# A change to a kernel

A Trainium2 kernel in raw Bass. Each change is traced through the code before it is run; then its result is given, and at the end why.

## The inputs

From the reference program:

~~~python
D_MODEL = 1024
BATCH = 1
SEQ = 1024
DEPTH = 1
CHUNK = 64
D_MIX = D_MODEL
D_CONV = D_MIX // 2
CONV_GROUPS = 8
CONV_WIDTH = 31
HEAD_DIM = 64
N_HEADS = (D_MIX - D_CONV) // HEAD_DIM
N_KV = 2
GROUP = N_HEADS // N_KV
WINDOW = 128
WINDOW_CHUNKS = WINDOW // CHUNK
IN_COLS = 2 * D_CONV + N_HEADS * HEAD_DIM + 2 * N_KV * HEAD_DIM
N_EXPERTS = 32
TOP_K = 4
D_FF = D_MODEL
SWIGLU_LIMIT = 7.0
SWIGLU_ALPHA = 1.702
EXPERT_BLOCK = 128
EPS = 1e-5
kernel_name = "hybrid_conformer_swa_sink_moe_block"
_drawn_inputs = setup_inputs
def setup_inputs(seed: int = 0) -> dict:
    key = jax.random.key(seed)
    ks = jax.random.split(key, 20)
    f32 = jnp.float32
    nrm = lambda k, shape, s: jax.random.normal(k, shape, f32) * s
    return {
        "x": nrm(ks[0], (BATCH, SEQ, D_MODEL), 1.0),
        "norm1_g": 1.0 + nrm(ks[1], (D_MODEL,), 0.02),
        "w_in": nrm(ks[2], (D_MODEL, IN_COLS), D_MODEL ** -0.5),
        "conv_w": nrm(ks[3], (CONV_WIDTH, D_CONV), CONV_WIDTH ** -0.5),
        "conv_b": nrm(ks[4], (D_CONV,), 0.02),
        "conv_ln_g": 1.0 + nrm(ks[5], (D_CONV,), 0.02),
        "conv_ln_b": nrm(ks[6], (D_CONV,), 0.02),
        "q_norm_g": 1.0 + nrm(ks[7], (HEAD_DIM,), 0.02),
        "k_norm_g": 1.0 + nrm(ks[8], (HEAD_DIM,), 0.02),
        "sinks": nrm(ks[9], (N_HEADS,), 1.0),
        "w_out": nrm(ks[10], (D_MIX, D_MODEL), D_MIX ** -0.5),
        "norm2_g": 1.0 + nrm(ks[11], (D_MODEL,), 0.02),
        "router_w": nrm(ks[12], (D_MODEL, N_EXPERTS), D_MODEL ** -0.5),
        "router_b": nrm(ks[13], (N_EXPERTS,), 0.01),
        "w1": nrm(ks[14], (N_EXPERTS, D_MODEL, 2 * D_FF), D_MODEL ** -0.5),
        "b1": nrm(ks[15], (N_EXPERTS, 2 * D_FF), 0.02),
        "w2": nrm(ks[16], (N_EXPERTS, D_FF, D_MODEL), D_FF ** -0.5),
        "b2": nrm(ks[17], (N_EXPERTS, D_MODEL), 0.02),
    }
def setup_inputs(seed=0):
    import zlib
    import numpy as np
    out = dict(_drawn_inputs(seed))
    spreads = {}
    factors = {'q_norm_g': 6.055, 'k_norm_g': 3.577, 'sinks': 4.121, 'b1': 5.498, 'b2': 6.289}
    for name, (base, spread) in spreads.items():
        noise = np.random.default_rng([zlib.crc32(name.encode()), seed]).standard_normal(out[name].shape)
        drawn = base * np.exp(spread * noise) if base else spread * noise
        out[name] = __import__('jax').numpy.asarray(drawn.astype(out[name].dtype))
    for name, factor in factors.items():
        out[name] = (out[name] * factor).astype(out[name].dtype)
    return out
~~~

## The kernel

This version passes the check below. Parts that the changes do not touch are left out, as marked.

~~~python
from contextlib import ExitStack
import numpy as np
import concourse.bass as bass
from concourse import mybir
P = 128
SEQ, D = 1024, 1024
NT = SEQ // P
KD = D // P
D_CONV, WIDTH = 512, 31
CT = D_CONV // P
PAD = WIDTH - 1
HD, NH, NKV = 64, 8, 2
# ... lines 13 to 16 left out
NE, TOPK, FF = 32, 4, 1024
MT = FF // P
SLOTS = 256
WIDTHS = [128, 136, 144, 152, 176, 192, 256]
TQ = 64
QMAX = NE + SEQ * TOPK // SLOTS
# ... lines 23 to 26 left out
def hybrid_block(nc, x, norm1_g, w_in, conv_w, conv_b, conv_ln_g, conv_ln_b, q_norm_g, k_norm_g, sinks,
                 w_out, norm2_g, router_w, router_b, w1, b1, w2, b2, out):
    f32, bf16, i32, u32 = mybir.dt.float32, mybir.dt.bfloat16, mybir.dt.int32, mybir.dt.uint32
    ALU, ACT, AX = mybir.AluOpType, mybir.ActivationFunctionType, mybir.AxisListType
# ... lines 31 to 34 left out
    with ExitStack() as ctx:
        ctx.enter_context(nc.allow_non_contiguous_dma(reason="small constants"))
        def sb(name, shape, dt=f32):
            return ctx.enter_context(nc.sbuf_tensor(name, shape, dt))
# ... lines 39 to 53 left out
        xT = part(96, KD, SLOTS)
        act = part(104, MT, SLOTS)
        yT = part(112, KD, SLOTS)
        g1 = part(120, 2, SLOTS)
        sg = part(122, 2, SLOTS)
        l1 = part(124, 2, SLOTS)
        tt = part(126, 2, SLOTS)
# ... lines 61 to 68 left out
        S = part(9.5, NH, WIN)
        prob = part(15.5, NH, SLOTS)
# ... lines 71 to 95 left out
        ident = sb("ident", [P, P])
        ones_f = sb("ones_f", [P, P])
# ... lines 98 to 100 left out
        iota_s = sb("iota_s", [P, SLOTS], bf16)
        iota_e = sb("iota_e", [P, NE])
        tokcode = sb("tokcode", [P, NT, 2], bf16)
        tokid = sb("tokid", [P, NT])
        qcol = sb("qcol", [P, 1])
        cols = sb("cols", [P, 32 + CT * WIDTH])
        b1T = sb("b1T", [P, NE * 2 * MT])
        rw = sb("rw", [P, KD, NE])
        sink = sb("sink", [P, NH])
        rb = sb("rb", [P, NE])
        mhalf = sb("mhalf", [P, 16])
        ss = sb("ss", [P, 3, 16])
        rs = sb("rs", [P, 3, 16])
        mx = sb("mx", [P, NH])
        nmx = sb("nmx", [P, NH])
        sd = sb("sd", [P, NH])
        es = sb("es", [P, NH])
        den = sb("den", [P, NH])
        rden = sb("rden", [P, NH])
        lg = sb("lg", [P, NE])
        lgT = sb("lgT", [P, P])
        fold = sb("fold", [P, NE])
        top8 = sb("top8", [P, 8])
        ix8 = sb("ix8", [P, 8], u32)
        ixf = sb("ixf", [P, 8])
        mk = sb("mk", [P, 2, NE])
        eg = sb("eg", [P, NE])
        gg = sb("gg", [P, NE])
        gs = sb("gs", [P, 4])
        Mb = sb("Mb", [P, NT, NE], bf16)
        Mf = sb("Mf", [P, NT, NE])
        pos = sb("pos", [P, NT, NE])
        nE = sb("nE", [P, NE])
# ... lines 134 to 146 stand in the diff
        idf = sb("idf", [P, 4])
        idx_next = sb("idx_next", [P, 2], i32)
        first_rows = sb("first_rows", [2, 2], i32)
        idx_cur = sb("idx_cur", [P, 2], i32)
        gate_cur = sb("gate_cur", [P, 2])
        lnv = sb("lnv", [P, 2, NT // 2])
        lnr = sb("lnr", [P, 2, NT // 2])
        b1c = sb("b1c", [P, 2 * MT])
        G1, G2, CB, LG, LB, QG, KG, CW = 0, 8, 16, 20, 24, 28, 29, 32
        def col(c):
            return cols[:, c:c + 1]
        bank = [ctx.enter_context(nc.psum_tensor(f"bank{b}", [P, HALF], f32)) for b in range(8)]
        x_in = [sem(f"x_in{t}") for t in range(NT)]
        wcv_in, wqkv_in, wo_in = [sem(f"wcv_in{i}") for i in range(2)], sem("wqkv_in"), sem("wo_in")
        first_tap, gate_mm, val_mm, rden_ready, s_clear = (
            sem(n) for n in ("first_tap", "gate_mm", "val_mm", "rden_ready", "s_clear"))
        rows_in, small_in = sem("rows_in"), sem("small_in")
        xh_in = [sem(f"xh_in{i}") for i in range(2)]
        b2_in, ident_ready, consts = sem("b2_in"), sem("ident_ready"), sem("consts")
        cols_mm, cols_done, b1_mm, b1_done = sem("cols_mm"), sem("cols_done"), sem("b1_mm"), sem("b1_done")
        xsq, xss, xrs, u_ready = sem("xsq"), sem("xss"), sem("xrs"), sem("u_ready")
        ut_mm, ut_act, ut_dve = sem("ut_mm"), sem("ut_act"), sem("ut_dve")
        glu_mm, glu_ev, z_ready = sem("glu_mm"), sem("glu_ev"), sem("z_ready")
        q_mm, kv_mm, q_ev, kv_ev = sem("q_mm"), sem("kv_mm"), sem("q_ev"), sem("kv_ev")
        hss, hrs, qn_ready = sem("hss"), sem("hrs"), sem("qn_ready")
        qt_mm, qt_ev, s_mm, s_ev = sem("qt_mm"), sem("qt_ev"), sem("s_mm"), sem("s_ev")
        m_ready, e_ready, p_ready = sem("m_ready"), sem("e_ready"), sem("p_ready")
        pt_mm, pt_ev, o_mm, o_ev = sem("pt_mm"), sem("pt_ev"), sem("o_mm"), sem("o_ev")
        conv_done, mean_mm, cen_done, csq_done, var_mm = (sem(n) for n in (
            "conv_done", "mean_mm", "cen_done", "csq_done", "var_mm"))
        lvar, lrs, ln_mm, cn_done, mix_ready = (sem(n) for n in ("lvar", "lrs", "ln_mm", "cn_done", "mix_ready"))
        wo_mm, h_half, h_ready, h_sq, h_rs, v_ready = (sem(n) for n in (
            "wo_mm", "h_half", "h_ready", "h_sq", "h_rs", "v_ready"))
        vt_mm, vt_ev, lg_mm, lg_neg, eg_ready, gate_ready, mask_ready, lt_mm, lt_ev, fold_ready = (
            sem(n) for n in ("vt_mm", "vt_ev", "lg_mm", "lg_neg", "eg_ready", "gate_ready", "mask_ready", "lt_mm", "lt_ev",
                             "fold_ready"))
# ... lines 183 to 185 left out
        rank_mm, diag_ready, tab_mm, tab_ready = (sem(n) for n in ("rank_mm", "diag_ready", "tab_mm", "tab_ready"))
# ... lines 187 to 196 left out
        dve_own, act_own, pool_own, dve_loop = sem("dve_own"), sem("act_own"), sem("pool_own"), sem("dve_loop")
# ... lines 198 to 222 left out
        def load_b2(sp, e):
            src = b2[e:e + 1, :] if isinstance(e, int) else b2[ds(e, 1), :]
            sp.dma_start(b2_rows, src.to_broadcast([P, D])).then_inc(b2_in, 16)
        @block.sync
        def _(sp):
# ... lines 228 to 240 left out
            for i, (lo, n) in enumerate(((0, P), (P, D_CONV - P))):
# ... lines 242 to 275 left out
            sp.wait_ge(tab_ready, 1)
            n_pass = sp.value_load(tabI[0:1, 3 * TQ:3 * TQ + 1], min_val=NE, max_val=QMAX)
            with sp.Fori(1, n_pass) as q:
                e = sp.value_load(tabI[0:1, ds(q, 1)], min_val=0, max_val=NE - 1)
# ... lines 280 to 298 left out
                                        in_offset=bass.IndirectOffsetOnAxis(ap=idx_next[:, h:h + 1], axis=0)
                                        ).then_inc(gath_in[h], 16)
        def add_rows(pool, h, rows):
            n = rows.shape[0]
            pool.indirect_dma_start(out=out2, out_offset=bass.IndirectOffsetOnAxis(ap=idx_cur[0:n, h:h + 1], axis=0),
                                    in_=rows, in_offset=None, compute_op=ALU.add).then_inc(added[h], 16)
        @block.gpsimd
        def _(pool):
            own = [0]
            def link(ins):
                own[0] += 1
                ins.then_inc(pool_own, 1)
                pool.wait_ge(pool_own, own[0])
            def rsqrt_mean(dst, src, n, done):
                w = src.shape[-1]
                link(pool.tensor_scalar(src, src, 1.0 / n, EPS, ALU.mult, ALU.add))
                pool.tensor_tensor(dst, src, mhalf[:, 0:w], ALU.pow).then_inc(done, 1)
            link(pool.memset(ident[:], 0.0))
            link(pool.affine_select(out=ident[:], in_=ident[:], compare_op=ALU.not_equal, fill=1.0, base=0,
                                    pattern=[[-1, P]], channel_multiplier=1))
            pool.sem_inc(ident_ready, 1)
            link(pool.memset(mhalf[:, 0:16], -0.5))
            link(pool.memset(zT[:, :, 0:PAD], 0.0))
            for t in range(NT):
                pool.wait_ge(xss, t + 1)
                rsqrt_mean(rs[:, 0, t:t + 1], ss[:, 0, t:t + 1], D, xrs)
            link(pool.memset(ones_f[:], 1.0))
            link(pool.memset(ones_ln[:], 1.0 / D_CONV))
            link(pool.memset(ones_b[:], 1.0))
            link(pool.affine_select(out=tri_b[:], in_=ones_b[:], compare_op=ALU.is_gt, fill=0.0, base=0,
                                    pattern=[[1, P]], channel_multiplier=-1))
            link(pool.memset(kT[:, 0:CHUNK], 0.0))
            link(pool.memset(prob, 0.0))
# ... lines 332 to 342 stand in the diff
                pool.wait_ge(glu_ev, 2 * (i + 1))
                c, h = divmod(i, 2)
                pool.tensor_tensor(zT[:, c, PAD + h * HALF:PAD + (h + 1) * HALF], sigb[:, i % 2, :],
                                   valb[:, i % 2, :], ALU.mult).then_inc(z_ready, 1)
            def qk_rsqrt(s):
                pool.wait_ge(hss, s + 1)
                if s >= 1:
                    pool.wait_ge(qn_ready, s)
                rsqrt_mean(rs[:, 1, 0:10], ss[:, 1, 0:10], HD, hrs)
            pool.wait_ge(b1_mm, 1)
            pool.memset(S, NEG).then_inc(s_clear, 1)
            for i in range(EARLY):
                glu(i)
            qk_rsqrt(0)
            for s in ATTN:
                if s + 1 < NT:
                    qk_rsqrt(s + 1)
                if unit_of(s) is not None:
                    glu(unit_of(s))
            for h in range(2):
                pool.wait_ge(lvar, h + 1)
                pool.tensor_tensor(lnr[:, h, :], lnv[:, h, :], mhalf[:, 0:NT // 2], ALU.pow).then_inc(lrs, 1)
            for t in range(NT):
                pool.wait_ge(h_sq, t + 1)
                rsqrt_mean(rs[:, 2, t:t + 1], ss[:, 2, t:t + 1], D, h_rs)
            for i in range(2):
                pool.wait_ge(row_out[i], 16 * (NT // 2))
            gather(pool, 1)
            for i in range(4):
                pool.wait_ge(h_out[i], 16 * (NT // 4))
            link(pool.memset(zeros, 0.0))
            for i in range(2):
                pool.indirect_dma_start(out=out2, out_offset=bass.IndirectOffsetOnAxis(ap=first_rows[:, i:i + 1], axis=0),
                                        in_=zeros, in_offset=None, compute_op=ALU.add).then_inc(added[i], 16)
            pool.wait_ge(tab_ready, 1)
            n_pass = pool.value_load(tabI[0:1, 3 * TQ:3 * TQ + 1], min_val=NE, max_val=QMAX)
            with pool.Fori(0, n_pass) as q:
                over = pool.value_load(tabI[0:1, ds(q + TQ, 1)])
# ... lines 381 to 394 left out
        def act_pass(a, q, over):
# ... lines 396 to 401 left out
            def take_yT(d):
                a.wait_ge(y_mm, q8 + d + 1)
                a.activation(yT[:, d, :], bank[2 + d % 2][:, 0:SLOTS], ACT.Copy).then_inc(yT_ev, 1)
# ... lines 405 to 435 left out
        def _(a):
            own = [0]
            def link(ins):
                own[0] += 1
                ins.then_inc(act_own, 1)
                a.wait_ge(act_own, own[0])
            def rows(v, n):
                return v.rearrange("(r c) -> r c", r=n)
            small = [(rows_b1, b1.rearrange("e (m c) -> (e m) c", c=P).rearrange("(g r) c -> r g c", r=P)),
                     (rw[:], router_w.rearrange("(k p) e -> p k e", p=P)),
                     (sink[:], rows(sinks, 1).to_broadcast([P, NH])),
                     (rb[:], rows(router_b, 1).to_broadcast([P, NE]))]
# ... lines 448 to 603 left out
            def gate_exp(t):
                a.wait_ge(lg_neg, t + 1)
                a.activation(eg[:], lg[:], ACT.Exp, bias=gs[:, 0:1]).then_inc(eg_ready, 1)
# ... lines 607 to 631 left out
            for i in range(4):
                a.wait_ge(xt_mm, i + 1)
                for k in (2 * i, 2 * i + 1):
                    last = a.activation(xT[:, k, :], bank[6 + i % 2][:, (k % 2) * SLOTS:(k % 2 + 1) * SLOTS], ACT.Copy,
# ... lines 636 to 638 left out
            a.wait_ge(tab_ready, 1)
            n_pass = a.value_load(tabI[0:1, 3 * TQ:3 * TQ + 1], min_val=NE, max_val=QMAX)
            with a.Fori(0, n_pass) as q:
                over = a.value_load(tabI[0:1, ds(q + 64, 1)])
                act_pass(a, q, over)
        OWN = 32
        def dve_pass(v, q, e, e_next, prep, one_hots, take_idx, take_xT):
            q8 = v.snap(q * 8)
            q32 = v.snap(q * OWN)
            own = [0]
            def link(ins):
                own[0] += 1
                ins.then_inc(dve_loop, 1)
                v.wait_ge(dve_loop, q32 + own[0])
            link(v.tensor_copy(b1c[:], b1T[:, ds(e * (2 * MT), 2 * MT)]))
            def hidden_a(m):
# ... lines 655 to 658 left out
                v.tensor_scalar(g1[:, r, :], bank[r][:, 0:SLOTS], b1c[:, m:m + 1], LIMIT, ALU.add, ALU.min
                                ).then_inc(g1_ready, 1)
                v.tensor_scalar(l1[:, r, :], bank[r][:, SLOTS:], b1c[:, MT + m:MT + m + 1], LIMIT + 1.0,
                                ALU.add, ALU.min).then_inc(hid_free, 1)
            def hidden_b(m):
                r = m % 2
                v.wait_ge(sg_ready, q8 + m + 1)
                own[0] += 1
                v.tensor_tensor(tt[:, r, :], g1[:, r, :], sg[:, r, :], ALU.mult).then_inc(dve_loop, 1)
                v.wait_ge(dve_loop, q32 + own[0])
                v.sem_inc(sg_free, 1)
                v.scalar_tensor_tensor(act[:, m, :], l1[:, r, :], 1.0 - LIMIT, tt[:, r, :], ALU.max, ALU.mult
# ... lines 671 to 698 left out
            v.sem_inc(dve_loop, OWN - own[0])
            v.wait_ge(b2_in, q * 16 + 16)
            for b in range(2):
                if b == 1:
                    take_xT(q4, 3)
                v.wait_ge(yt_ev, q * 2 + b + 1)
                for h in range(2):
                    y = ytok[:, h, b * HALF:(b + 1) * HALF]
                    last = v.scalar_tensor_tensor(y, b2_rows[:, b * HALF:(b + 1) * HALF], gate_cur[:, h:h + 1], y,
                                                  ALU.mult, ALU.add)
            last.then_inc(y_ready, 1)
        @block.vector
        def _(v):
            own = [0]
            def link(ins):
                own[0] += 1
                ins.then_inc(dve_own, 1)
                v.wait_ge(dve_own, own[0])
            v.wait_ge(cols_mm, 1)
            v.tensor_copy(cols[:, 0:30], bank[4][:, 0:30])
            v.tensor_copy(cols[:, CW:CW + CT * WIDTH], bank[4][:, CW:CW + CT * WIDTH]).then_inc(cols_done, 1)
            def norm_x(t):
                v.wait_ge(xrs, t + 1)
                v.tensor_scalar(xin[:, t, :], xin[:, t, :], rs[:, 0, t:t + 1], None, ALU.mult).then_inc(u_ready, 1)
            def take_uT(g):
                h, k = divmod(g, KD)
                v.wait_ge(ut_mm, g + 1)
                v.tensor_scalar(uT[:, k, h * HALF:(h + 1) * HALF], bank[7][:], col(G1 + k), None, ALU.mult
                                ).then_inc(ut_dve, 1)
            for t in range(5):
                norm_x(t)
            v.wait_ge(cols_done, 1)
            for t in range(5, NT):
                take_uT(2 * t - 9)
                norm_x(t)
            for g in range(7, 2 * KD, 2):
# ... lines 735 to 744 stand in the diff
            v.wait_ge(b1_mm, 1)
            link(v.tensor_copy(b1T[:], bank[5][:]))
            b1v = b1T[:].rearrange("p (e s) -> p e s", e=NE)
            v.tensor_scalar_add(b1v[:, :, MT:], b1v[:, :, MT:], 1.0).then_inc(b1_done, 1)
            SPLIT = 16
            taps = [(0, 0, 1, j) for j in range(1, 1 + SPLIT)]
            taps += [(0, 0, 2, j) for j in range(1 + SPLIT, WIDTH)]
            taps += [(0, 1, 2, j) for j in range(1, 1 + SPLIT)]
            for c in range(1, CT):
                for h in range(2):
                    taps += [(c, h, h + 1, j) for j in range(1, WIDTH)]
            def tap(c, lo, hi, j):
                v.wait_ge(first_tap, 2 * c + hi)
                lo, n = lo * HALF, (hi - lo) * HALF
                out_ = cT[:, c, lo:lo + n]
                link(v.scalar_tensor_tensor(out_, zT[:, c, lo + j:lo + j + n], col(CW + c * WIDTH + j), out_,
                                            ALU.mult, ALU.add))
                if c == CT - 1 and j == WIDTH - 1:
                    v.sem_inc(conv_done, 1)
            def some_taps(n, blocks):
                halves = 0
                while taps and halves < 2 * n and 2 * taps[0][0] + taps[0][2] <= blocks:
                    halves += taps[0][2] - taps[0][1]
                    tap(*taps.pop(0))
            def norm_qk(s, blocks):
                v.wait_ge(q_ev, s + 1)
                v.tensor_reduce(ss[:, 1, 0:10], sq.rearrange("p (h d) -> p h d", d=HD), AX.X, ALU.add
                                ).then_inc(hss, 1)
                some_taps(2.5, blocks)
                v.wait_ge(hrs, s + 1)
                if s >= 1:
                    v.wait_ge(qt_mm, s)
                r = rs[:, 1, 0:10]
                v.tensor_tensor(qn[:, 0:GROUP], qs[:, 0:HALF].rearrange("p (g j d) -> p j g d", g=NKV, j=GROUP),
                                r[:, 0:NH].rearrange("p (g j) -> p j g", g=NKV).unsqueeze(3)
                                .to_broadcast([P, GROUP, NKV, HD]), ALU.mult)
                v.tensor_tensor(qn[:, GROUP], qs[:, HALF:HALF + P].rearrange("p (g d) -> p g d", g=NKV),
                                r[:, NH:10].unsqueeze(2).to_broadcast([P, NKV, HD]), ALU.mult).then_inc(qn_ready, 1)
            def softmax_a(s):
                v.wait_ge(s_ev, 4 * s + 4)
                link(v.tensor_reduce(mx[:], S, AX.X, ALU.max))
                link(v.tensor_tensor(mx[:], mx[:], sink[:], ALU.max))
                v.tensor_scalar_mul(nmx[:], mx[:], -1.0)
                v.tensor_tensor(sd[:], sink[:], mx[:], ALU.subtract).then_inc(m_ready, 1)
            def softmax_b(s):
                v.wait_ge(e_ready, s + 1)
                link(v.tensor_tensor(den[:], den[:], es[:], ALU.add))
                v.reciprocal(rden[:], den[:]).then_inc(rden_ready, 1)
            def center(h):
                v.wait_ge(mean_mm, h + 1)
                for c in range(CT):
                    t_ = cT[:, c, h * HALF:(h + 1) * HALF]
                    v.tensor_tensor(t_, t_, bank[5][:], ALU.subtract).then_inc(cen_done, 1)
# ... lines 798 to 800 left out
            def rescale(h):
                v.wait_ge(ln_mm, h + 1)
                v.wait_ge(cen_done, CT * (h + 1))
                for c in range(CT):
                    t_ = cT[:, c, h * HALF:(h + 1) * HALF]
                    v.tensor_tensor(t_, t_, bank[4][:], ALU.mult).then_inc(cn_done, 1)
# ... lines 807 to 834 left out
            def residual(t):
# ... lines 836 to 838 left out
                for b in range(2):
                    v.wait_ge(wo_mm, 2 * t + b + 1)
                    v.tensor_tensor(hb[:, t % 4, b * HALF:(b + 1) * HALF], bank[mixed_bank(t) + b][:],
                                    xh[:, t % 2, b * HALF:(b + 1) * HALF], ALU.add).then_inc(h_ready if b else h_half, 1)
            def norm_v(t):
# ... lines 844 to 846 left out
                v.tensor_scalar(vrow[:, t % 2, 0:D], hb[:, t % 4, :], rs[:, 2, t:t + 1], None, ALU.mult)
            def route(t):
                v.wait_ge(lg_mm, t + 1)
                v.wait_ge(h_rs, t + 1)
                link(v.scalar_tensor_tensor(lg[:], bank[6][:, P:P + NE], rs[:, 2, t:t + 1], rb[:], ALU.mult, ALU.add))
                link(v.max(top8[:], lg[:]))
                v.tensor_scalar_mul(gs[:, 0:1], top8[:, 0:1], -1.0).then_inc(lg_neg, 1)
                link(v.max_index(ix8[:], top8[:], lg[:]))
                link(v.tensor_copy(ixf[:], ix8[:]))
                link(v.tensor_scalar(mk[:, 0, :], iota_e[:], ixf[:, 0:1], None, ALU.is_equal))
                for k in range(1, TOPK):
                    dst = Mf[:, t, :] if k == TOPK - 1 else mk[:, k % 2, :]
                    link(v.scalar_tensor_tensor(dst, iota_e[:], ixf[:, k:k + 1], mk[:, (k - 1) % 2, :],
                                                ALU.is_equal, ALU.add))
                v.tensor_copy(Mb[:, t, :], Mf[:, t, :]).then_inc(mask_ready, 1)
                v.wait_ge(eg_ready, t + 1)
                link(v.tensor_tensor(gg[:], eg[:], Mf[:, t, :], ALU.mult))
                link(v.tensor_reduce(gs[:, 1:2], gg[:], AX.X, ALU.add))
                link(v.reciprocal(gs[:, 2:3], gs[:, 1:2]))
                v.tensor_scalar(vrow[:, t % 2, D:ROW], gg[:], gs[:, 2:3], None, ALU.mult).then_inc(gate_ready, 1)
            for t in range(NT + 1):
                if t < NT:
                    residual(t)
                    if t == 0:
                        deviation(1)
                        softmax_b(NT - 1)
                        rescale(1)
                    if t < NT - 1:
                        norm_v(t)
                if 1 <= t <= NT:
                    route(t - 1)
            v.wait_ge(rank_mm, 1)
            pos_mm = bank[0][:, 0:NT * NE].rearrange("p (t e) -> p t e", e=NE)
            link(v.tensor_copy(nE[:], bank[0][:, NT * NE:NT * NE + NE]))
            link(v.scalar_tensor_tensor(rka[:, :, 0], tokid[:], nE[:, 0:1], pos_mm[:, :, 0], ALU.add, ALU.subtract))
            link(v.tensor_tensor(rkd[:, :, 0], pos_mm[:, :, 0], rka[:, :, 0], ALU.subtract))
            link(v.tensor_tensor(rkd[:, :, 0], rkd[:, :, 0], Mf[:, :, 0], ALU.mult))
            link(v.tensor_tensor(r8[:], rka[:, :, 0], rkd[:, :, 0], ALU.add))
            def prep(ranks, base):
                return v.tensor_scalar(r8[:], ranks, base, None, ALU.subtract)
            def one_hots():
                for t in range(NT):
                    last = v.tensor_scalar(onehot[:, t, :], iota_s[:], r8[:, t:t + 1], None, ALU.is_equal)
                last.then_inc(oh_ready, 1)
            one_hots()
            v.tensor_copy(pos[:], pos_mm)
            def take_idx():
                halves = idf[:].rearrange("p (h c) -> p c h", c=2)
                return v.tensor_copy(idf[:], bank[6][:, 0:4]), lambda: v.scalar_tensor_tensor(
                    idx_next[:], halves[:, 0], float(P), halves[:, 1], ALU.mult, ALU.add)
            v.wait_ge(idx_mm, 1)
# ... lines 898 to 959 stand in the diff
                    last = v.tensor_scalar(xT[:, k, :], bank[6][:, (k % 2) * SLOTS:(k % 2 + 1) * SLOTS],
                                           col(G2 + k), None, ALU.mult)
                last.then_inc(xt_ev, 1)
            v.sem_inc(hid_free, 2)
            v.sem_inc(sg_free, 2)
            link(v.tensor_tensor(rka[:], tokid[:].unsqueeze(2).to_broadcast([P, NT, NE]), pos[:], ALU.subtract))
            link(v.tensor_tensor(rka[:], rka[:], nE[:].unsqueeze(1).to_broadcast([P, NT, NE]), ALU.add))
            link(v.tensor_tensor(rkd[:], pos[:], rka[:], ALU.subtract))
            link(v.tensor_tensor(rkd[:], rkd[:], Mf[:], ALU.mult))
            link(v.tensor_tensor(rank[:], rka[:], rkd[:], ALU.add))
            for i in range(4):
                v.wait_ge(h_out[i], 16 * (NT // 4))
            v.wait_ge(tab_ready, 1)
            n_pass = v.value_load(tabI[0:1, 3 * TQ:3 * TQ + 1], min_val=NE, max_val=QMAX)
            with v.Fori(0, n_pass) as q:
                e = v.value_load(tabI[0:1, ds(q, 1)])
                e_next = v.value_load(tabI[0:1, ds(q + 1, 1)])
                dve_pass(v, q, e, e_next, prep, one_hots, take_idx, take_xT)
        def pe_pass(pe, q, n, halves, slots_to_tokens, trans_x):
            mm = pe.matmul
            q2, q4, q8 = pe.snap(q * 2), pe.snap(q * 4 + 4), pe.snap(q * 8)
            q16, q32 = pe.snap(q * 16 + 16), pe.snap(q * 32 + 32)
            for m in range(MT):
                if m % 4 == 0:
                    pe.wait_ge(w1_in[m // 4], q32)
                pe.wait_ge(hid_free, q8 + m + 1)
                for side in range(2):
                    lo = side * FF + m * P
                    for k in range(KD):
                        if m == 0 and side == 0 and k % 2 == 0:
                            pe.wait_ge(xt_ev, q4 - 3 + k // 2)
                        last = mm(bank[m % 2][:, side * SLOTS:side * SLOTS + n],
# ... lines 992 to 996 left out
            def down(d, ms):
# ... lines 998 to 1001 left out
                for m in ms:
                    if d == 0 or (d == 1 and m == MT - 1):
                        pe.wait_ge(act_ready, q8 + m + 1)
                    last = mm(bank[2 + d % 2][:, 0:n],
# ... lines 1006 to 1009 left out
            def trans_y(d):
# ... lines 1011 to 1016 left out
                pe.transpose(bank[4 + d // 4][:, c:c + P], yT[:, d, 0:P], ident[:])
                last = pe.transpose(bank[7][:, c:c + P], yT[:, d, P:], ident[:])
                if d % 4 == 3:
                    last.then_inc(yt_mm, 1)
            def down_rows(b, ms):
# ... lines 1022 to 1024 left out
                for m in ms:
                    if b == 0:
                        pe.wait_ge(act_ready, q8 + m + 1)
                    last = mm(bank[4 + b][:], act[:, m, 0:P], w2_sb[:, m, b * HALF:(b + 1) * HALF],
# ... lines 1029 to 1070 left out
        def _(pe):
            mm = pe.matmul
            pe.wait_ge(ident_ready, 1)
            pe.wait_ge(rows_in, 16 * N_ROWS)
            pe.transpose(bank[4][:, 0:30], rows30[0:30, :], ident[0:30, 0:30])
            for c in range(CT):
                last = pe.transpose(bank[4][:, CW + c * WIDTH:CW + (c + 1) * WIDTH], rows_cw[0:WIDTH, c * P:(c + 1) * P],
                                    ident[0:WIDTH, 0:WIDTH])
            last.then_inc(cols_mm, 1)
            def trans_u(h):
                pe.wait_ge(u_ready, 4 * (h + 1))
                for g in range(h * KD, (h + 1) * KD):
                    if g >= 2:
                        pe.wait_ge(ut_act if g % 2 == 0 else ut_dve, g // 2)
                    for t in range(4):
                        last = pe.transpose(bank[6 + g % 2][:, t * P:(t + 1) * P],
                                            xin[:, 4 * h + t, (g % KD) * P:(g % KD + 1) * P], ident[:])
                    last.then_inc(ut_mm, 1)
            def gated(i, side, dst):
                c, h = divmod(i, 2)
                lo = side * D_CONV + c * P
                for k in range(KD):
                    last = mm(dst[:], w_cv[:, k, lo:lo + P], uT[:, k, h * HALF:(h + 1) * HALF],
                              start=k == 0, stop=k == KD - 1)
                return last
            for i in range(EARLY):
# ... lines 1097 to 1099 left out
                else:
                    pe.wait_ge(small_in, 16 * N_SMALL)
                    for g in range(4):
                        last = pe.transpose(bank[5][:, g * P:(g + 1) * P], rows_b1[:, g, :], ident[:])
# ... lines 1104 to 1117 left out
            def proj_q(s):
# ... lines 1119 to 1123 left out
                for k in range(KD):
                    last = mm(bank[4][:], uT[:, k, s * P:(s + 1) * P], w_qkv[:, k, 0:HALF], start=k == 0,
                              stop=k == KD - 1)
                last.then_inc(q_mm, 1)
            def proj_kv(s):
# ... lines 1129 to 1133 left out
                for k in range(KD):
                    last = mm(bank[5][:, 0:2 * P], uT[:, k, s * P:(s + 1) * P], w_qkv[:, k, HALF:QKV], start=k == 0,
                              stop=k == KD - 1)
                last.then_inc(kv_mm, 1)
            def trans_q(s):
# ... lines 1139 to 1142 left out
                for j in range(GROUP):
                    pe.transpose(bank[6][:, j * P:(j + 1) * P], flat[:, j, :], ident[:])
                if s >= 1 and unit_of(s - 1) is not None:
                    pe.wait_ge(glu_ev, 2 * unit_of(s - 1) + 2)
                pe.transpose(bank[7][:, 0:P], flat[:, GROUP, :], ident[:]).then_inc(qt_mm, 1)
            def scores(s):
# ... lines 1149 to 1151 left out
                for b in range(4):
# ... lines 1153 to 1156 left out
                    for h in (2 * b, 2 * b + 1):
                        g, j = divmod(h, GROUP)
                        last = mm(bank[b][:, (h % 2) * WIN:(h % 2 + 1) * WIN], qT[g * HD:(g + 1) * HD, j, :],
                                  kT[g * HD:(g + 1) * HD, s * P:s * P + WIN], start=True, stop=True)
                    last.then_inc(s_mm, 1)
            def trans_p(s):
                pe.wait_ge(p_ready, s + 1)
                for g in range(NKV):
                    for j in range(GROUP):
                        last = pe.transpose(bank[g][:, j * P:(j + 1) * P], prob[:, g * GROUP + j, P:2 * P], ident[:])
# ... lines 1167 to 1171 left out
                for h in range(NH):
                    last = pe.transpose(bank[older_bank(s)][:, h * CHUNK:(h + 1) * CHUNK], prob[0:CHUNK, h, 0:P],
                                        ident[0:CHUNK, 0:CHUNK])
                last.then_inc(pt_mm, 1)
            def weigh_v(s):
                pe.wait_ge(pt_ev, 3 * s + 3)
                for g in range(NKV):
                    o = bank[o_bank(s)][g * HD:(g + 1) * HD, :]
                    last = mm(o, vv[:, s, g * HD:(g + 1) * HD], PTc[:, g * GROUP:(g + 1) * GROUP, :],
                              start=True, stop=s == 0)
                    if s >= 1:
                        last = mm(o.rearrange("p (j q) -> p j q", j=GROUP)[:, :, 0:CHUNK],
# ... lines 1184 to 1186 left out
            def out_half(t, part_, sides=(0, 1)):
# ... lines 1188 to 1200 left out
                for b in sides:
                    for i in range(CT):
                        src = (aT if part_ == 0 else cT)[:, i, t * P:(t + 1) * P]
                        k = i + (CT if part_ == 0 else 0)
                        last = mm(bank[mixed_bank(t) + b][:], src, w_o[:, k, b * HALF:(b + 1) * HALF],
# ... lines 1206 to 1208 left out
            def mean_sum(h, lo, hi):
# ... lines 1210 to 1215 left out
                for c in range(lo, hi):
                    last = mm(bank[5][:], ones_ln[:], cT[:, c, h * HALF:(h + 1) * HALF], start=c == 0, stop=c == CT - 1)
                if hi == CT:
                    last.then_inc(mean_mm, 1)
            def var_sum(h):
# ... lines 1221 to 1225 left out
                for t in range(NT // 2):
                    for c in range(CT):
                        last = mm(bank[4][:, t:t + 1], sqT[:, c, t * P:(t + 1) * P], ones_ln[:, 0:1], start=c == 0,
                                  stop=c == CT - 1)
                last.then_inc(var_mm, 1)
            def spread(h):
                pe.wait_ge(lrs, h + 1)
                for t in range(NT // 2):
                    last = pe.transpose(bank[4][:, t * P:(t + 1) * P], lnr[:, h, t:t + 1].to_broadcast([P, P]), ident[:])
# ... lines 1235 to 1263 left out
            pe.wait_ge(fold_ready, 1)
            def fold_logits(u):
                pe.wait_ge(lt_ev, u + 1)
                mm(bank[6][:, P:P + NE], lgT[:], fold[:], start=True, stop=True).then_inc(lg_mm, 1)
            for t in range(NT + 1):
# ... lines 1269 to 1271 left out
                if 1 <= t <= NT:
# ... lines 1273 to 1277 left out
                    for b in range(2):
# ... lines 1279 to 1281 left out
                        for k in range(4):
                            c = 4 * b + k
                            last = pe.transpose(bank[4 + b][:, k * P:(k + 1) * P],
                                                hb[:, u % 4, c * P:(c + 1) * P], ident[:])
# ... lines 1286 to 1301 left out
                if 1 <= t <= NT:
# ... lines 1303 to 1306 left out
                    for j in range(2):
                        for g in range(4):
                            last = mm(bank[6][g * NE:(g + 1) * NE, 0:P], rw[:, 4 * j + g, :], vT[:, 4 * j + g, :],
                                      start=j == 0, stop=j == 1)
                    last.then_inc(lt_mm, 1)
                if t == 1:
                    trans_p(NT - 1)
                    weigh_v(NT - 1)
            fold_logits(NT - 1)
            def rank_terms(t, us):
                for u in us:
                    pe.wait_ge(mask_ready, u + 1)
                    last = mm(bank[0][:, t * NE:(t + 1) * NE], tri_b[:] if u == t else ones_b[:], Mb[:, u, :],
                              start=u == 0, stop=u == min(t, NT - 1))
                return last
            pe.wait_ge(h_ready, NT)
            for t in range(NT - 1):
                rank_terms(t, range(t + 1))
            rank_terms(NT, range(NT))
            rank_terms(NT - 1, range(NT)).then_inc(rank_mm, 1)
            def slots_to_tokens(n):
                pe.wait_ge(oh_ready, n)
                for h in range(2):
                    for t in range(NT):
                        last = mm(bank[6][:, 2 * h:2 * h + 2], onehot[:, t, h * P:(h + 1) * P], tokcode[:, t, :],
                                  start=t == 0, stop=t == NT - 1)
                last.then_inc(idx_mm, 1)
            def trans_x(before, i, halves=2):
                if i >= 1:
                    pe.wait_ge(xt_ev, before + i)
                for k in (2 * i, 2 * i + 1):
                    for h in range(halves):
                        last = pe.transpose(bank[6][:, (k % 2) * SLOTS + h * P:(k % 2) * SLOTS + (h + 1) * P],
# ... lines 1340 to 1347 stand in the diff
                for k in (2 * i, 2 * i + 1):
                    last = pe.transpose(bank[6 + i % 2][:, (k % 2) * SLOTS + h * P:(k % 2) * SLOTS + (h + 1) * P],
                                        gath[:, h, k * P:(k + 1) * P], ident[:])
                if h == 1:
                    last.then_inc(xt_mm, 1)
            for h in range(2):
# ... lines 1354 to 1361 stand in the diff
            n_laps = pe.value_load(tabI[0:1, 3 * TQ + 1:3 * TQ + 2], min_val=1, max_val=2)
            for h in range(2):
                first_x(3, h)
            done = pe.alloc_register("passes_done")
            pe.reg_mov(done, 0)
            with pe.Fori(0, n_laps) as lap:
                lap_base = pe.snap(lap * (len(WIDTHS) * P))
                def passes(begin, end, n, halves):
                    with pe.Fori(begin, end):
                        q = pe.snap(done, min_val=0, max_val=QMAX - 1)
                        pe_pass(pe, q, n, halves, slots_to_tokens, trans_x)
                        pe.reg_add(done, done, 1)
                for i, n in enumerate(WIDTHS):
                    first = pe.snap(done, min_val=0, max_val=QMAX)
                    entry = pe.value_load(tabI[0:1, ds(first + 2 * TQ, 1)])
                    entry = pe.snap(entry - lap_base)
                    with pe.If(entry < (i + 1) * P):
                        length = pe.snap(entry - i * P, min_val=1, max_val=QMAX)
                        if i > 0:
                            passes(0, length, n, 2)
                        else:
                            with pe.If(length > 1):
                                passes(1, length, n, 1)
                            passes(0, 1, n, 2)
_INS = ["x", "norm1_g", "w_in", "conv_w", "conv_b", "conv_ln_g", "conv_ln_b", "q_norm_g", "k_norm_g", "sinks",
        "w_out", "norm2_g", "router_w", "router_b", "w1", "b1", "w2", "b2"]
def kernel(**inputs):
    import concourse.bacc as bacc
    from concourse.bass_utils import run_bass_kernel_spmd
    nc = bacc.Bacc("TRN2", target_bir_lowering=False, num_devices=1)
    arrays, args = {}, []
    for name in _INS:
        a = np.ascontiguousarray(inputs[name])
# ... lines 1395 to 1400 left out
~~~

## The check

Each version is built for the chip and then run in the instruction-level simulator with its race detector on. The run must end, and the outputs must be finite and agree with the reference within bounds. A version can fail by a data race, a semaphore race, a deadlock, NaN or inf, wrong values, a read of memory that it has not written, or a refusal by the build. The simulator fills memory that was never written with NaN and refuses most reads of bytes that still belong to an earlier tile.

## Change 1, to the kernel above

~~~diff
--- before.py
+++ after.py
@@ -134,13 +134,15 @@
         rka = sb("rka", [P, NT, NE])
         rkd = sb("rkd", [P, NT, NE])
         rank = sb("rank", [P, NT, NE])
-        cum = sb("cum", [P, 2, 16 + NE])
-        tb = sb("tb", [P, 3, NE])
-        tc = sb("tc", [P, 16])
-        limits = sb("limits", [P, len(WIDTHS) - 1])
-        diag = sb("diag", [P, 4 * TQ + 4])
-        iota_q = sb("iota_q", [P, TQ])
-        trow = sb("trow", [P, 3, TQ])
+        cand = sb("cand", [P, 5, P])
+        given = sb("given", [P, P])
+        least = sb("least", [P, P])
+        iota_c = sb("iota_c", [P, P])
+        dead = sb("dead", [P, 1])
+        wraps = sb("wraps", [P, 1])
+        place = sb("place", [P, TQ])
+        tc = sb("tc", [P, 9])
+        diag = sb("diag", [P, 4 * TQ])
         tabI = sb("tabI", [P, 3 * TQ + 4], i32)
         baseB = sb("baseB", [P, 64])
         r8 = sb("r8", [P, NT])
@@ -332,11 +334,11 @@
             for dst, pattern, cm in ((iota_s[:], [[1, SLOTS]], 0), (iota_e[:], [[1, NE]], 0),
                                      (tokcode[:, :, 0], [[1, NT]], 0), (tokcode[:, :, 1], [[0, NT]], 1),
                                      (tokid[:], [[P, NT]], 1), (qcol[:], [[0, 1]], 1),
-                                     (iota_q[:], [[1, TQ]], 0)):
+                                     (iota_c[:], [[1, P]], 0), (given[:], [[SLOTS, P // NE], [0, NE]], 0)):
                 link(pool.iota(dst, pattern=pattern, base=0, channel_multiplier=cm,
                                allow_small_or_imprecise_dtypes=True))
-            for i, n in enumerate(WIDTHS[:-1]):
-                pool.memset(limits[:, i:i + 1], float(n))
+            link(pool.memset(least[:], 0.0))
+            link(pool.memset(least[:, 0:NE], -1.0))
             link(pool.iota(first_rows[:], pattern=[[2, 2]], base=0, channel_multiplier=1))
             pool.sem_inc(consts, 1)
             def glu(i):
@@ -735,10 +737,11 @@
                 take_uT(g)
             v.wait_ge(ident_ready, 1)
             v.tensor_reduce(fold[:], ident[:].rearrange("p (g e) -> p e g", g=4), AX.X, ALU.add).then_inc(fold_ready, 1)
-            v.memset(cum[:], 0.0)
-            v.memset(diag[:, 4 * TQ:], 0.0)
             v.wait_ge(consts, 1)
-            link(v.tensor_scalar(tc[:, 10:11], qcol[:], float(TQ), 1000.0, ALU.is_ge, ALU.mult))
+            v.wait_ge(fold_ready, 1)
+            link(v.tensor_tensor(lg[:], fold[:], iota_e[:], ALU.mult))
+            link(v.tensor_reduce(tc[:, 0:1], lg[:], AX.X, ALU.add))
+            link(v.tensor_scalar(tc[:, 1:2], qcol[:], tc[:, 0:1], float(SLOTS // NE), ALU.subtract, ALU.mult))
             v.wait_ge(small_in, 16 * N_SMALL)
             for k in range(KD):
                 v.tensor_scalar(rw[:, k, :], rw[:, k, :], col(G2 + k), None, ALU.mult)
@@ -898,62 +901,44 @@
             first, second = take_idx()
             link(first)
             second().then_inc(idx_ready, 1)
-            link(v.tensor_scalar(tb[:, 0, :], nE[:], float(SLOTS), 1.0, ALU.is_gt, ALU.add))
-            link(v.scalar_tensor_tensor(tb[:, 1, :], nE[:], 2.0 * SLOTS, tb[:, 0, :], ALU.is_gt, ALU.add))
-            link(v.scalar_tensor_tensor(cum[:, 0, 16:], nE[:], 3.0 * SLOTS, tb[:, 1, :], ALU.is_gt, ALU.add))
-            for i in range(5):
-                k = 1 << i
-                link(v.tensor_tensor(cum[:, (i + 1) % 2, 16:], cum[:, i % 2, 16:], cum[:, i % 2, 16 - k:16 + NE - k],
-                                     ALU.add))
-            last_pass = cum[:, 1, 16:]
-            link(v.tensor_scalar(tb[:, 0, :], last_pass, qcol[:], None, ALU.is_le))
-            link(v.tensor_tensor(tb[:, 1, :], tb[:, 0, :], last_pass, ALU.mult))
-            v.tensor_reduce(tc[:, 0:1], tb[:, 0, :], AX.X, ALU.add)
-            link(v.tensor_reduce(tc[:, 1:2], tb[:, 1, :], AX.X, ALU.max))
-            link(v.tensor_scalar(tb[:, 0, :], iota_e[:], tc[:, 0:1], None, ALU.is_equal))
-            link(v.tensor_tensor(tb[:, 1, :], tb[:, 0, :], nE[:], ALU.mult))
-            v.tensor_reduce(tc[:, 2:3], tb[:, 1, :], AX.X, ALU.add)
-            link(v.tensor_tensor(tc[:, 3:4], qcol[:], tc[:, 1:2], ALU.subtract))
-            link(v.tensor_scalar_mul(tc[:, 3:4], tc[:, 3:4], float(SLOTS)))
-            link(v.tensor_tensor(tc[:, 4:5], tc[:, 2:3], tc[:, 3:4], ALU.subtract))
-            link(v.tensor_scalar(tb[:, 0, 0:len(WIDTHS) - 1], limits[:], tc[:, 4:5], None, ALU.is_lt))
-            link(v.tensor_reduce(tc[:, 5:6], tb[:, 0, 0:len(WIDTHS) - 1], AX.X, ALU.add))
-            link(v.tensor_scalar_min(tc[:, 0:1], tc[:, 0:1], float(NE - 1)))
-            of_pass = ident[:, 0:TQ]
-            keys, circ, hits = trow[:, 0, :], trow[:, 1, :], trow[:, 2, :]
-            EXPERT, BASE, TIER, VALID, OWN_KEY, AT, RUN, PAST, WRAP, PACK = 0, 3, 5, 6, 7, 8, 9, 10, 11, 12
+            ROUNDS = P // NE
+            left, tier, circ, keys, hits = (cand[:, i, :] for i in range(5))
+            EXPERT, BASE, OWN_KEY, OWN_CIRC, AT, RUN, WRAP, TIER, PACK = range(9)
             def t1(c):
                 return tc[:, c:c + 1]
-            link(v.tensor_scalar(t1(VALID), qcol[:], last_pass[:, NE - 1:NE], None, ALU.is_lt))
-            link(v.tensor_scalar(t1(AT), t1(VALID), -float(TQ), float(TQ), ALU.mult, ALU.add))
-            link(v.tensor_tensor(t1(TIER), t1(TIER), t1(AT), ALU.add))
-            v.tensor_scalar(diag[:, 0:TQ], of_pass, t1(TIER), None, ALU.mult).then_inc(diag_ready, 1)
+            link(v.tensor_tensor(left.rearrange("p (j e) -> p j e", j=ROUNDS), nE[:].unsqueeze(1).to_broadcast([P, ROUNDS, NE]),
+                                 given[:].rearrange("p (j e) -> p j e", j=ROUNDS), ALU.subtract))
+            link(v.tensor_scalar(tier, left, float(WIDTHS[0]), None, ALU.is_gt))
+            for n in WIDTHS[1:-1]:
+                link(v.scalar_tensor_tensor(tier, left, float(n), tier, ALU.is_gt, ALU.add))
+            link(v.tensor_tensor(hits, left, least[:], ALU.is_le))
+            link(v.scalar_tensor_tensor(tier, hits, float(TQ), tier, ALU.mult, ALU.add))
+            v.tensor_reduce(dead[:], hits, AX.X, ALU.add)
+            link(v.tensor_scalar(circ, tier, tier[:, 0:1], None, ALU.subtract))
+            link(v.tensor_scalar(keys, circ, 0.0, float(len(WIDTHS)), ALU.is_lt, ALU.mult))
+            v.tensor_reduce(wraps[:], keys, AX.X, ALU.max)
+            link(v.tensor_tensor(circ, circ, keys, ALU.add))
+            link(v.scalar_tensor_tensor(keys, circ, float(P), iota_c[:], ALU.mult, ALU.add))
+            link(v.tensor_tensor(hits, keys, ident[:], ALU.mult))
+            link(v.tensor_reduce(t1(OWN_KEY), hits, AX.X, ALU.add))
+            v.tensor_scalar(t1(OWN_CIRC), t1(OWN_KEY), qcol[:], 1.0 / P, ALU.subtract, ALU.mult)
+            link(v.tensor_scalar(hits, keys, t1(OWN_KEY), None, ALU.is_lt))
+            link(v.tensor_reduce(t1(AT), hits, AX.X, ALU.add))
+            link(v.tensor_scalar(hits, circ, t1(OWN_CIRC), None, ALU.is_equal))
+            v.tensor_reduce(t1(RUN), hits, AX.X, ALU.add)
+            link(v.tensor_tensor(t1(WRAP), t1(OWN_CIRC), tier[:, 0:1], ALU.add))
+            link(v.scalar_tensor_tensor(t1(PACK), t1(WRAP), float(P), t1(RUN), ALU.mult, ALU.add))
+            link(v.tensor_scalar(t1(TIER), t1(WRAP), float(len(WIDTHS)), -float(len(WIDTHS)), ALU.is_ge, ALU.mult))
+            link(v.tensor_tensor(t1(TIER), t1(TIER), t1(WRAP), ALU.add))
+            link(v.tensor_scalar(place[:], iota_c[:, 0:TQ], t1(AT), None, ALU.is_equal))
+            for i, c in enumerate((EXPERT, TIER, PACK, BASE)):
+                last = v.tensor_scalar(diag[:, i * TQ:(i + 1) * TQ], place[:], t1(c), None, ALU.mult)
+            last.then_inc(diag_ready, 1)
             v.wait_ge(tab_mm, 1)
-            link(v.tensor_copy(hits, bank[1][:, 0:TQ]))
-            link(v.tensor_scalar(circ, hits, hits[:, 0:1], None, ALU.subtract))
-            link(v.tensor_scalar(keys, circ, 0.0, float(len(WIDTHS)), ALU.is_lt, ALU.mult))
-            link(v.tensor_tensor(circ, circ, keys, ALU.add))
-            link(v.scalar_tensor_tensor(keys, circ, float(TQ), iota_q[:], ALU.mult, ALU.add))
-            link(v.tensor_tensor(circ, keys, of_pass, ALU.mult))
-            link(v.tensor_reduce(t1(OWN_KEY), circ, AX.X, ALU.add))
-            link(v.tensor_scalar(circ, keys, t1(OWN_KEY), None, ALU.is_lt))
-            link(v.tensor_reduce(t1(AT), circ, AX.X, ALU.add))
-            link(v.tensor_scalar(circ, hits, t1(TIER), None, ALU.is_equal))
-            link(v.tensor_reduce(t1(RUN), circ, AX.X, ALU.add))
-            link(v.tensor_scalar(diag[:, 4 * TQ:4 * TQ + 1], t1(TIER), hits[:, 0:1], None, ALU.is_lt))
-            link(v.scalar_tensor_tensor(t1(WRAP), diag[:, 4 * TQ:4 * TQ + 1], float(len(WIDTHS)), t1(TIER), ALU.mult,
-                                        ALU.add))
-            link(v.scalar_tensor_tensor(t1(PACK), t1(WRAP), float(P), t1(RUN), ALU.mult, ALU.add))
-            link(v.tensor_tensor(t1(AT), t1(AT), t1(PAST), ALU.add))
-            link(v.tensor_scalar(circ, iota_q[:], t1(AT), None, ALU.is_equal))
-            for i, c in enumerate((EXPERT, TIER, PACK, BASE)):
-                last = v.tensor_scalar(diag[:, i * TQ:(i + 1) * TQ], circ, t1(c), None, ALU.mult)
-            last.then_inc(diag_ready, 1)
-            v.wait_ge(tab_mm, 2)
             v.tensor_copy(tabI[:, 0:3 * TQ], bank[1][:, 0:3 * TQ])
             v.tensor_copy(baseB[:], bank[1][:, 3 * TQ:4 * TQ])
-            v.tensor_scalar(tabI[:, 3 * TQ + 1:3 * TQ + 2], bank[1][:, 4 * TQ:4 * TQ + 1], 0.0, 1.0, ALU.is_gt, ALU.add)
-            v.tensor_copy(tabI[:, 3 * TQ:3 * TQ + 1], last_pass[:, NE - 1:NE]).then_inc(tab_ready, 1)
+            v.tensor_scalar(tabI[:, 3 * TQ + 1:3 * TQ + 2], wraps[:], 0.0, 1.0, ALU.is_gt, ALU.add)
+            v.tensor_scalar(tabI[:, 3 * TQ:3 * TQ + 1], dead[:], -1.0, float(P), ALU.mult, ALU.add).then_inc(tab_ready, 1)
             def take_xT(before, i):
                 v.wait_ge(xt_mm, before + i + 1)
                 for k in (2 * i, 2 * i + 1):
@@ -1340,8 +1325,6 @@
                                             gath[:, h, k * P:(k + 1) * P], ident[:])
                 last.then_inc(xt_mm, 1)
             slots_to_tokens(1)
-            pe.wait_ge(diag_ready, 1)
-            mm(bank[1][:, 0:TQ], ones_f[:], diag[:, 0:TQ], start=True, stop=True).then_inc(tab_mm, 1)
             def first_x(i, h):
                 if i >= 2 and h == 0:
                     pe.wait_ge(xt_ev, i - 1)
@@ -1354,8 +1337,9 @@
                 pe.wait_ge(gath_in[h], 16)
                 for i in range(2):
                     first_x(i, h)
-            pe.wait_ge(diag_ready, 2)
-            mm(bank[1][:, 0:4 * TQ + 4], ones_f[:], diag[:], start=True, stop=True).then_inc(tab_mm, 1)
+                if h == 0:
+                    pe.wait_ge(diag_ready, 1)
+                    mm(bank[1][:, 0:4 * TQ], ones_f[:], diag[:], start=True, stop=True).then_inc(tab_mm, 1)
             for h in range(2):
                 first_x(2, h)
             pe.wait_ge(tab_ready, 1)
~~~

### Trace

1. The diff, hunk by hunk.
 - Allocation: `cum`, `tb`, `limits`, `iota_q`, `trow` go. `cand` [P,5,128], `given`, `least`, `iota_c`, `dead`, `wraps`, `place` come. `tc` shrinks to 9 columns, `diag` to 256.
 - Pool constants: iota into `iota_c` and `given`, two memsets of `least`. The `limits` memsets go.
 - Early DVE: two memsets go. A wait on `fold_ready` and three ops using `lg`, `tc[:,0:2]` come.
 - Table: one round trip through bank 1 instead of two, with `tab_mm` counted to 1. `tabI`, `baseB` are filled.
 - PE: the first `diag_ready`/`tab_mm` matmul goes. The other moves between the two `first_x` halves.

2. Space. Removed per partition: 384+384+64+24+1040+256+768 = 2920 B. Added: 2560+3·512+8+256+36+1024 = 5420 B. Growth is 2500 B. The full total cannot be formed, since many allocations are left out.

3. Pool constants. `given` has pattern `[[SLOTS, P // NE], [0, NE]]`: 4·32 = 128 elements, the row's length, with values 0, 256, 512, 768 in blocks of 32. `iota_c` counts 0..127. `least` is set to 0 throughout, then -1 in columns 0..31. Could the two overlapping memsets run out of order? Each is in `link`, which waits on `pool_own` before the next, and `consts` rises only after the linked `first_rows` iota. DVE reads all of these after `v.wait_ge(consts, 1)`. Every new constant is written before its first read.

4. Early DVE. `fold[p,e]` is 1 where p%32 = e. Its reduce increments `fold_ready`, which DVE then waits for, so the same-engine read after write is ordered by a semaphore. `lg = fold*iota_e`, and the sum gives `tc0 = p%32`. Then `tc1 = (p - p%32)*8`: p=0 gives 0, p=37 gives 256, p=127 gives 768. That is expert and base for candidate p = 32j+e. Does this use of `lg` collide with routing? `route` writes `lg` much later on the same queue, after these linked ops, and ACT reads it only after `lg_neg`. `tc0` and `tc1` are never rewritten: the later columns are 2 to 8. No cycle arises, because `fold_ready` comes from an instruction already ahead in DVE's own queue.

5. Live candidates and tiers. `left[j,e] = nE[e] - 256j`; all views are [P,4,32]. `nE` holds the same counts in every partition, being produced by a matmul with `ones_b`. Tier counts the limits 128, 136, 144, 152, 176, 192 exceeded: one op for `WIDTHS[0]`, five for `WIDTHS[1:-1]`, giving 0..6. Dead means `left <= least`. Round 0 compares with -1, so an expert with no tokens still has one pass. Rounds 1 to 3 are live when nE > 256, 512, 768, the removed code's comparisons. Dead tiers become 0+64 = 64. `dead` counts them, and `n_pass = 128 - dead`, at least 32 and at most 32+16 = 48 = `QMAX`.

6. Sort keys. `circ = tier - tier[:,0:1]`; negatives gain 7. Candidate 0 has circ 0. Example t0 = 3: tier 3 gives 0, tier 6 gives 3, tier 0 gives -3+7 = 4, dead gives 61. Even with t0 = 6 dead gives 58, above every live value. `keys = circ*128 + index` is unique and at most 8319, exact in fp32. The identity picks each partition's own key. (key - p)/128 restores circ exactly. AT is a permutation of 0..127, and candidate 0 has key 0, hence AT 0. That matters because the first gather was built from expert 0 with base 0, and the table agrees.

7. Columns. `WRAP = circ + tier0`: in the example tier 0 wraps to 7, tier 6 stays 6, dead is 64. `PACK = WRAP*128 + RUN`, with RUN at most 48 for live ones. `TIER` subtracts 7 when WRAP >= 7, restoring 0 for the wrapped case. Dead entries yield 57 as tier but sit at AT >= `n_pass`. Is anything past `n_pass` read harmfully? `e_next` at q+1 reads an expert p%32, within 0..31. PE may read `entry` at `done == n_pass`: 8192 plus RUN, minus at most 896, stays above 7·128, so no `If` is taken. In lap 0 a wrapped entry is at least 897, also not below 896; lap 1 subtracts 896. `wraps` is 7 or 0, giving `n_laps` 2 or 1. Equal-tier passes now run round by round across experts, but each carries its own expert and base, so the covered slots are the same.

8. Same-engine hazards. The Vector page of the Trainium skill warns that a same-engine read after write without a semaphore may be stale, and that one intervening op removes it. Before the `diag` writes, the table block's unlinked writers are `dead`, `wraps`, `OWN_CIRC`, `RUN`. `OWN_CIRC` is followed by the linked `hits` and AT ops before its read; `RUN` by the linked WRAP; `dead` and `wraps` by dozens. Write after read: `hits` is read by the unlinked `dead` reduce and rewritten only after several linked ops, and `keys` is rewritten after the linked `circ` op. VectorE is strict FIFO per the PSUM page, so a later op's completion wait covers them. `place` is linked before the four `diag` writes, and the last of those increments `diag_ready`. Up to and including the `diag` writes, all operands are SBUF fp32 with legal [P,1] scalars.

9. PE and bank 1. PE waits `gath_in[0]`, transposes `first_x(0,0)` and `first_x(1,0)` into banks 6 and 7, waits `diag_ready` 1, then does one matmul of 256 columns, 1024 B, within bank 1. Can this hang? DVE between `idx_ready` and `diag_ready` has no wait besides its own links; its next outside wait is `tab_mm` 1, which this matmul supplies. The printed Pool gather of half 1 waits on `row_out`, not on the table. `first_x(2,0)` waits `xt_ev` 1, fed by `xt_mm`, which comes after half 1. No cycle.

10. Does the move expose bank 1? The old first write came earlier, also after `diag_ready` 1; the new one is later on PE's queue and nothing new uses bank 1 in between. DVE reads bank 1 after `tab_mm` 1, and PE passes `tab_ready` before `pe_pass` writes it again. Each table column has at most one nonzero partition, so the ones-matmul returns it intact. The shorter `diag` is wholly written, so its dropped memset is not missed.

11. Stale names and counts. In the printed lines no use of a removed buffer and no wait for `tab_mm` 2 or `diag_ready` 2 remains. Left-out lines cannot be checked.

12. Weighing. The riskiest new access is PE's read of `diag` in a single trip, with bank 1 written mid-gather; `pe.wait_ge(diag_ready, 1)` and `v.wait_ge(tab_mm, 1)` close it. Remaining doubt is the unseen space total and the two-dimensional iota pattern on a flat row. The forecast is a pass.

Verdict before the run: it passes the check (chance of passing: 85 in 100).

### Result

The version passed the check. It also gave the right result on a Trainium2 chip.

## Why change 1 passed

A near version failed with a data race:

~~~text
RaceCondition: Single-core race (core 0)
READ(fold) without proper synchronization with prior op WRITE(fold) which is DVE instruction #19, but this READ is only synchronized with DVE instructions through #17.
Prior Instruction I-1314 : DVE TensorReduce wait:S[ident_ready]>=1 out=[dt.float32@fold_set:[[32, 128], [1, 32]]] in=[dt.float32@ident_set:[[128, 128], [1, 32], [32, 4]]] op=AluOpType.add axis=AxisListType.X  update:S[fold_ready]++1
Current Instruction I-1317 : DVE TensorTensor wait:S[dve_own]>=0 out=[dt.float32@lg_set:[[32, 128], [1, 32]]] in=[dt.float32@fold_set:[[32, 128], [1, 32]], dt.float32@iota_e_set:[[32, 128], [1, 32]]] op=AluOpType.mult  update:S[dve_own]++1
~~~

From that version to this one:

~~~diff
--- before.py
+++ after.py
@@ -739,5 +739,5 @@
             v.tensor_reduce(fold[:], ident[:].rearrange("p (g e) -> p e g", g=4), AX.X, ALU.add).then_inc(fold_ready, 1)
             v.wait_ge(consts, 1)
-            v.wait_ge(dve_own, own[0])
+            v.wait_ge(fold_ready, 1)
             link(v.tensor_tensor(lg[:], fold[:], iota_e[:], ALU.mult))
             link(v.tensor_reduce(tc[:, 0:1], lg[:], AX.X, ALU.add))
~~~

The change gives `fold` a second reader. In the kernel before the change no printed DVE line read it. The writer is `v.tensor_reduce(fold[:], ...).then_inc(fold_ready, 1)`, and PE's `pe.wait_ge(fold_ready, 1)` guards its use in `fold_logits`. Now `link(v.tensor_tensor(lg[:], fold[:], iota_e[:], ALU.mult))` reads it on DVE itself, next after the write but for waits.

The line that keeps this right is `v.wait_ge(fold_ready, 1)`. The near version had `v.wait_ge(dve_own, own[0])` there. The reduce is not in `link`, so it raises `fold_ready` and never `dve_own`. No linked op had come before, so `own[0]` was 0, which the message prints as `wait:S[dve_own]>=0`: a wait that is always met. The message names the pair, I-1314 writing `fold` and I-1317 reading it, and says the read is synchronized only through DVE instruction #17 while the write is #19.

The deciding rule comes from the message and the Trainium skill's VectorE page: DVE's program order does not make a same-engine read after write safe. It takes an explicit drain, or a wait on a semaphore at a value reached only after the producer has completed, such as one that the producer, or a compute op after it on DVE, increments.

The table block's unlinked writes are separated from their reads by linked ops, and the single `diag` matmul is held by `diag_ready` and `tab_mm`.

The trace in hindsight. Step 4 decided it: it noted that the `fold` reduce raises `fold_ready` and that the new wait orders the read on the same engine. The near version shows that this one line was needed. Step 12 ranked `diag` and bank 1 as riskier and left `fold` out of its summary, though step 4 had closed it. The pass settles the two doubts left open there: the space fits, and the two-dimensional iota pattern on `given[:]` builds and gives right values. It also settles step 11's reserve about left-out lines. The right result on the chip was reported separately from the simulator's pass.

To carry over. When a change adds a reader on the engine that writes a buffer, check that an explicit drain stands between, or that its wait names a semaphore at a value reached only after that write has completed, such as one that the writer, or a later compute op on that in-order engine, increments; a wait on a chain counter the writer never joined, still at 0, orders nothing.
